# A change to a kernel

A Trainium2 kernel in Tile for eight cores. Each change is traced through the code before it is run; then its result is given, and at the end why.

## The inputs

From the reference program:

~~~python
D_MODEL = 1024
BATCH = 1
SEQ = 512
DEPTH = 1
CHUNK = 64
HEAD_DIM = 64
A_HEADS = 8
A_LEFT_CHUNKS = 8
A_BAND = (A_LEFT_CHUNKS + 1) * CHUNK
A_MAX_REL = 128
B_Q_HEADS = 8
B_KV_HEADS = 2
B_GROUP = B_Q_HEADS // B_KV_HEADS
B_WINDOW = 128
B_BAND_CHUNKS = B_WINDOW // CHUNK
B_BAND = B_BAND_CHUNKS * CHUNK
D_A = A_HEADS * HEAD_DIM
D_BQ = B_Q_HEADS * HEAD_DIM
D_BKV = B_KV_HEADS * HEAD_DIM
N_BRANCH = 2
D_IN = 3 * D_A + D_BQ + 2 * D_BKV + N_BRANCH * D_MODEL
D_FF = ((8 * D_MODEL // 3 + 255) // 256) * 256
ROPE_THETA = 10000.0
RMS_EPS = 1e-6
FFN_RES = 0.5
NEG_INF = -1e30
kernel_name = "hybrid_chunked_relbias_swa_sink_macaron"
_drawn_inputs = setup_float32
def setup_float32(seed: int = 0) -> dict:
    key = jax.random.key(0)
    ks = jax.random.split(key, 16)
    f32 = jnp.float32
    def w(k, shape, fan_in):
        return jax.random.normal(k, shape, f32) * (fan_in ** -0.5)
    def gain(k):
        return 1.0 + 0.02 * jax.random.normal(k, (DEPTH, D_MODEL), f32)
    return {
        "x": jax.random.normal(ks[0], (BATCH, SEQ, D_MODEL), f32),
        "g_ffn1": gain(ks[1]),
        "w_ffn1_gu": w(ks[2], (DEPTH, D_MODEL, 2 * D_FF), D_MODEL),
        "w_ffn1_down": w(ks[3], (DEPTH, D_FF, D_MODEL), D_FF),
        "g_mix": gain(ks[4]),
        "w_in": w(ks[5], (DEPTH, D_MODEL, D_IN), D_MODEL),
        "a_rel_bias": 0.5 * jax.random.normal(ks[6], (DEPTH, A_HEADS, 2 * A_MAX_REL + 1), f32),
        "b_sinks": jax.random.normal(ks[7], (DEPTH, B_Q_HEADS), f32),
        "w_branch_a": w(ks[8], (DEPTH, D_A, D_MODEL), D_A),
        "w_branch_b": w(ks[9], (DEPTH, D_BQ, D_MODEL), D_BQ),
        "w_out": w(ks[10], (DEPTH, D_MODEL, D_MODEL), D_MODEL),
        "g_ffn2": gain(ks[11]),
        "w_ffn2_gu": w(ks[12], (DEPTH, D_MODEL, 2 * D_FF), D_MODEL),
        "w_ffn2_down": w(ks[13], (DEPTH, D_FF, D_MODEL), D_FF),
        "g_final": 1.0 + 0.02 * jax.random.normal(ks[14], (D_MODEL,), f32),
    }
def setup_float32(seed=0):
    import zlib
    import numpy as np
    out = dict(_drawn_inputs(seed))
    spreads = {}
    factors = {'g_ffn1': 6.101, 'g_mix': 8.0, 'b_sinks': 8.0, 'g_ffn2': 7.181, 'g_final': 2.873}
    for name, (base, spread) in spreads.items():
        noise = np.random.default_rng([zlib.crc32(name.encode()), seed]).standard_normal(out[name].shape)
        drawn = base * np.exp(spread * noise) if base else spread * noise
        out[name] = __import__('jax').numpy.asarray(drawn.astype(out[name].dtype))
    for name, factor in factors.items():
        out[name] = (out[name] * factor).astype(out[name].dtype)
    return out
def setup_inputs():
    return {k: jnp.asarray(v).astype(jnp.bfloat16) for k, v in setup_float32(0).items()}
~~~

## The kernel

This version passes the check below.

~~~python
import numpy as np
import concourse.bass as bass
import concourse.tile as tile
from concourse import mybir
BF = mybir.dt.bfloat16
F16 = mybir.dt.float16
F32 = mybir.dt.float32
I32 = mybir.dt.int32
AF = mybir.ActivationFunctionType
AL = mybir.AluOpType
GROUPS = [list(range(8))]
CORES = ("core_a", "core_b", "hbm")
D, S, HB = 1024, 512, 256
FF, FC = 2816, 352
NEG = -1e30
RSQRT_MAGIC = 1597463007.0
PS_SCALE = 1.0 / 16.0
def input_shard_spec():
    return {
        "w_ffn1_down": (None, CORES, None),
        "w_ffn2_down": (None, CORES, None),
        "a_rel_bias": (None, CORES, None),
        "b_sinks": (None, CORES),
        "w_branch_a": (None, None, CORES),
        "w_branch_b": (None, None, CORES),
        "w_out": (None, CORES, None),
    }
TP, TC, TS, TE = 0, 64, 64 + 512, 64 + 1024
def _tables():
    t = np.zeros((128, TE + 32), np.float32)
    for i in range(32):
        t[64 + i + 32, TP + i] = -1.0
        t[64 + i, TP + i + 32] = 1.0
    inv = 10000.0 ** (-np.arange(32, dtype=np.float32) / 32)
    ang = np.arange(512, dtype=np.float32)[None, :] * inv[:, None].astype(np.float32)
    t[64:96, TC:TC + 512] = np.cos(ang)
    t[96:128, TC:TC + 512] = np.cos(ang)
    t[64:96, TS:TS + 512] = np.sin(ang)
    t[96:128, TS:TS + 512] = np.sin(ang)
    for p in range(128):
        t[p, TE + p % 32] = 1.0
    return t.astype(np.float16)
def kernel(tc, ins, outs):
    nc = tc.nc
    out = outs[0]
    x = ins["x"]
    tab_d = nc.inline_tensor(_tables(), name="const_tables")
    with (
        tc.sbuf_pool(name="cst", bufs=1) as cst,
        tc.sbuf_pool(name="big", bufs=1) as big,
        tc.sbuf_pool(name="wk", bufs=2) as wk,
        tc.psum_pool(name="ps", bufs=8) as ps,
        tc.tile_pool(name="dr", bufs=1, space=bass.MemoryType.DRAM) as dr,
    ):
        pid = nc.sync.partition_id()
        def bank(shape=(128, 512), dt=F32):
            return ps.tile(list(shape), dt, name="bk", tag="bk")
        P2 = range(2)
        a2a_src = [[[big.tile([128, 8, 4, 32], F16, name=f"as{s}{h}{p}") for p in P2] for h in P2] for s in range(3)]
        a2a_dst = [[[big.tile([128, 8, 128], F16, name=f"ad{s}{h}{p}") for p in (P2 if s + h < 3 else (0,))] for h in P2] for s in range(3)]
        ag_src = [[[cst.tile([128, 4, 32], F16, name=f"gs{s}{h}{p}") for p in P2] for h in P2] for s in range(2)]
        ag_dst = [[[big.tile([128, 8, 128], F16, name=f"gd{s}{h}{p}") for p in P2] for h in P2] for s in range(2)]
        r_src = [[cst.tile([128, 32], F32, name=f"rs{s}{h}") for h in P2] for s in range(2)]
        r_dst = [[big.tile([128, 8, 32], F32, name=f"rd{s}{h}") for h in P2] for s in range(2)]
        o_src = [cst.tile([128, 256], F16, name=f"os{h}") for h in P2]
        o_dst = [big.tile([128, 8, 256], F16, name=f"od{h}") for h in P2]
        y_src = [cst.tile([128, 256], BF, name=f"ys{h}") for h in P2]
        y_dst = [big.tile([128, 8, 256], BF, name=f"yd{h}") for h in P2]
        tail_dst = [big.tile([128, 8, 64], F16, name=f"adt{p}") for p in P2]
        shared = [t[:] for t in tail_dst] + [t[:] for g in (a2a_dst + ag_dst) for l in g for t in l] + [t[:] for g in (r_dst + [o_dst, y_dst]) for t in g]
        with tc.collective(replica_groups=GROUPS, shared_outs=shared, sems=32) as cc, tc.manual_schedule():
            sem_i = [0]
            def exch(dst, src, **kw):
                sem = cc.sems[sem_i[0]]
                sem_i[0] += 1
                inc = cc.remote_dma_broadcast_einops(dst, src, remote_sem=sem, **kw)
                cc.wait_inc(sem, inc, acquire=[dst])
            gl1 = cst.tile([8, 128], BF, name="gl1")
            gl = cst.tile([24, 128], BF, name="gl")
            sinkb = cst.tile([128, 1], BF, name="sinkb")
            x_sb = [big.tile([128, D], BF, name=f"x{t}") for t in range(4)]
            xr = x[0].rearrange("(t p) d -> p t d", p=128)
            for t in P2:
                nc.scalar.dma_start(out=x_sb[t][:, 0:512], in_=xr[:, t, 0:512])
            nc.scalar.dma_start(out=gl1[:], in_=ins["g_ffn1"][0].rearrange("(k p) -> k p", p=128))
            nc.scalar.preload_act_table(AF.Silu)
            def hold(dma, inst):
                tc.add_manual_dep(dma.ins, inst.ins.name, mybir.DependencyInfo(mybir.DependencyClass.Sync, mybir.DependencyReason.DATA), reason="pace")
            class GU:
                def __init__(self, w, tiles, rest):
                    self.v = w[0].rearrange("(k p) (e f) -> p k e f", p=128, e=2)
                    self.t, self.r = tiles, rest
                def load(self, c, after=None):
                    for e in P2:
                        d = nc.sync.dma_start(out=self.t[c][:, :, e, :], in_=self.v[:, 2 * c:2 * c + 2, e, bass.ds(pid * FC, 256)])
                        if after is not None:
                            hold(d, after)
                def load_rest(self, after=None):
                    for e in P2:
                        d = nc.sync.dma_start(out=self.r[:, :, e, :], in_=self.v[:, :, e, bass.ds(pid * FC + 256, FC - 256)])
                        if after is not None:
                            hold(d, after)
                def w(self, k, e, j, n):
                    if j == 2:
                        return self.r[:, k, e, :]
                    return self.t[k // 2][:, k % 2, e, j * 128:j * 128 + n]
            wdn_t = big.tile([128, 3, D], BF, name="wdn")
            def load_dn(w, after=None):
                wt = wdn_t
                for p in P2:
                    cs = slice(p * 512, p * 512 + 512)
                    for d in (
                        nc.sync.dma_start(out=wt[:, 0:2, cs], in_=w[0, 0:256, cs].rearrange("(k p) n -> p k n", p=128)),
                        nc.sync.dma_start(out=wt[0:96, 2, cs], in_=w[0, 256:352, cs]),
                    ):
                        if after is not None:
                            hold(d, after)
                return wt
            wgu_t = [big.tile([128, 2, 2, 256], BF, name=f"wgu{c}") for c in range(4)]
            wgr_t = big.tile([128, 8, 2, FC - 256], BF, name="wgr")
            w1 = GU(ins["w_ffn1_gu"], wgu_t, wgr_t)
            w2 = GU(ins["w_ffn2_gu"], wgu_t, wgr_t)
            w1.load(0)
            for t in P2:
                nc.sync.dma_start(out=x_sb[t][:, 512:1024], in_=xr[:, t, 512:1024])
            for c in (1, 2, 3):
                w1.load(c)
            w1.load_rest()
            for t in (2, 3):
                nc.sync.dma_start(out=x_sb[t][:], in_=xr[:, t, :])
            wd1 = load_dn(ins["w_ffn1_down"])
            xo = cst.tile([64, D], BF, name="xo")
            xv = x[0].rearrange("(h r i) d -> h r i d", h=2, r=8)
            for h in P2:
                nc.sync.dma_start(out=xo[h * 32:(h + 1) * 32, :], in_=xv[h, bass.ds(pid, 1), :, :])
            for i, nm in enumerate(("g_mix", "g_ffn2")):
                nc.sync.dma_start(out=gl[i * 8:(i + 1) * 8, :], in_=ins[nm][0].rearrange("(k p) -> k p", p=128))
            nc.sync.dma_start(out=gl[16:24, :], in_=ins["g_final"].rearrange("(k p) -> k p", p=128))
            nc.sync.dma_start(out=sinkb[:], in_=ins["b_sinks"][0:1, 0:1].to_broadcast([128, 1]))
            win = [big.tile([128, 8, 128], BF, name=f"win{i}") for i in range(5)]
            wv = ins["w_in"][0].rearrange("(k p) n -> p k n", p=128)
            kvh = pid // 4
            def load_win(i, after=None):
                pieces = {
                    0: ((0, 64, pid * 64), (64, 64, pid * 64 + 1536)),
                    1: ((0, 64, pid * 64 + 512), (64, 64, kvh * 64 + 2048)),
                    2: ((0, 64, pid * 64 + 1024), (64, 64, kvh * 64 + 2176)),
                    3: ((0, 128, pid * 128 + 2304),),
                    4: ((0, 128, pid * 128 + 3328),),
                }[i]
                for off, n, src in pieces:
                    d = nc.sync.dma_start(out=win[i][:, :, off:off + n], in_=wv[:, :, bass.ds(src, n)])
                    if after is not None:
                        hold(d, after)
            load_win(0)
            tab = cst.tile([128, TE + 32], F16, name="tab")
            nc.sync.dma_start(out=tab[:], in_=tab_d[:, :])
            perm = tab[64:128, TP:TP + 64]
            sel = tab[:, TE:TE + 32]
            cos, sin = tab[64:128, TC:TC + 512], tab[64:128, TS:TS + 512]
            rb = ins["a_rel_bias"]
            rext = dr.tile([1, 640], BF, name="rext")
            r0 = rb[0, 0:1, 256:257]
            rx = lambda a, ap: bass.AP(rext[:].tensor, rext[0:1, a:a + 1].offset, ap)
            nc.sync.dma_start(out=rext[:, 0:256], in_=rb[0, 0:1, 1:257])
            nc.sync.dma_start(out=rx(256, [[1, 384], [1, 1]]), in_=bass.AP(r0.tensor, r0.offset, [[0, 384], [1, 1]]))
            btr = cst.tile([128, 512], BF, name="btr")
            identb = cst.tile([128, 128], BF, name="identb")
            ident = cst.tile([128, 128], F16, name="ident")
            identf = cst.tile([128, 128], F32, name="identf")
            ones = cst.tile([128, 128], BF, name="ones")
            onesf = cst.tile([128, 128], F32, name="onesf")
            nc.gpsimd.memset(ones[:], 1.0)
            nc.gpsimd.affine_select(out=identb[:], in_=ones[:], compare_op=AL.is_equal, fill=0.0, base=0, pattern=[[-1, 128]], channel_multiplier=1)
            warm = cst.tile([128, 512], BF, name="warm")
            nc.vector.memset(warm[:], 0.0)
            nc.vector.memset(onesf[:], 1.0)
            nc.vector.tensor_copy(out=ident[:], in_=identb[:])
            nc.vector.tensor_copy(out=identf[:], in_=identb[:])
            maskb = cst.tile([128, 256], BF, name="maskb")
            nc.vector.memset(maskb[:], 0.0)
            nc.vector.memset(maskb[:, 0:64], NEG)
            nc.vector.memset(maskb[64:128, 64:128], NEG)
            nc.vector.memset(maskb[0:64, 192:256], NEG)
            def keep_warm(n):
                t = bank()
                for _ in range(n):
                    nc.tensor.matmul(t[:], warm[:, 0:128], warm[:], start=True, stop=True)
            keep_warm(6)
            gt1 = cst.tile([128, 8], F32, name="gt1")
            gt = cst.tile([128, 24], F32, name="gt")
            def gcol(i, p):
                return gt[:, (i - 1) * 8 + 4 * p:(i - 1) * 8 + 4 * p + 4].unsqueeze(2).to_broadcast([128, 4, 32])
            def rsqrt_steps(y_ap, ss_ap, shape):
                xm = wk.tile(shape, F32, name="xm")
                y = wk.tile(shape, F32, name="ry")
                a = wk.tile(shape, F32, name="ra")
                v = nc.vector
                al = 64.0 / 9.0
                return [
                    lambda: v.tensor_scalar(out=xm[:], in0=ss_ap, scalar1=al / D, scalar2=al * 1e-6, op0=AL.mult, op1=AL.add),
                    lambda: v.tensor_scalar(out=y[:].bitcast(I32), in0=xm[:].bitcast(I32), scalar1=-0.5, scalar2=RSQRT_MAGIC, op0=AL.mult, op1=AL.add),
                    lambda: v.tensor_tensor(out=a[:], in0=y[:], in1=y[:], op=AL.mult),
                    lambda: v.tensor_tensor(out=xm[:], in0=a[:], in1=xm[:], op=AL.mult),
                    lambda: v.scalar_tensor_tensor(out=a[:], in0=xm[:], scalar=-10.0 / 3.0, in1=xm[:], op0=AL.add, op1=AL.mult),
                    lambda: v.scalar_tensor_tensor(out=y_ap, in0=a[:], scalar=5.0, in1=y[:], op0=AL.add, op1=AL.mult),
                ]
            def run(*fs):
                r = None
                for f in fs:
                    r = f()
                return r
            xT = [big.tile([128, 8, HB], F16, name=f"xT{h}") for h in P2]
            Rx = [big.tile([128, HB], F32, name=f"Rx{h}") for h in P2]
            def x_transpose(h, c):
                nb = 4 if h == 0 and c == 0 else 2
                tps = [bank((128, 4 // nb, 256), BF) for _ in range(nb)]
                for j in range(4):
                    for t in P2:
                        k = 4 * c + j
                        nc.tensor.transpose(tps[j % nb][:, j // nb, t * 128:(t + 1) * 128], x_sb[2 * h + t][:, k * 128:(k + 1) * 128], identb[:])
                def ev(j):
                    k = 4 * c + j
                    src = tps[j % nb][:, j // nb, :]
                    if j % 2 == 0:
                        nc.vector.tensor_scalar(out=xT[h][:, k, :], in0=src, scalar1=gt1[:, k:k + 1], scalar2=None, op0=AL.mult)
                    else:
                        nc.scalar.activation(xT[h][:, k, :], src, AF.Copy, scale=gt1[:, k:k + 1])
                return [lambda j=j: ev(j) for j in range(4)]
            def x_squares(h, t, eng=None, c=None):
                if xss[h] is None:
                    xss[h] = wk.tile([128, 4], F32, name="ssx")
                junk = wk.tile([128, D], BF, name="junk", tag="sb")
                cs = slice(0, D) if c is None else slice(c * 512, c * 512 + 512)
                acc = xss[h][:, (0 if c is None else 2 * c) + t:(0 if c is None else 2 * c) + t + 1]
                xa = x_sb[2 * h + t][:, cs]
                if eng is not None:
                    nc.vector.tensor_tensor_reduce(out=junk[:, cs], in0=xa, in1=xa, scale=1.0, scalar=0.0, op0=AL.mult, op1=AL.add, accum_out=acc)
                else:
                    nc.scalar.activation(junk[:, cs], xa, AF.Square, accum_out=acc)
            xss = [None, None]
            def x_newton(h):
                rs = wk.tile([128, 2], F32, name="rsx")
                st = rsqrt_steps(rs[:], xss[h][:, 0:2], [128, 2])
                if h == 0:
                    st.insert(0, lambda: nc.vector.tensor_tensor(out=xss[h][:, 0:2], in0=xss[h][:, 0:2], in1=xss[h][:, 2:4], op=AL.add))
                return rs, st
            def x_diag(rs):
                hi = wk.tile([128, 2, 128], BF, name="dgh")
                lo = wk.tile([128, 2, 128], BF, name="dgl")
                for t in P2:
                    nc.vector.tensor_scalar(out=hi[:, t, :], in0=identb[:], scalar1=rs[:, t:t + 1], scalar2=None, op0=AL.mult)
                for t in P2:
                    nc.vector.scalar_tensor_tensor(out=lo[:, t, :], in0=identb[:], scalar=rs[:, t:t + 1], in1=hi[:, t, :], op0=AL.mult, op1=AL.subtract)
                return hi, lo
            def x_scale_bcast(h, dg):
                rp = bank()
                for i in P2:
                    nc.tensor.matmul(rp[:, 0:256], ones[:], dg[i][:].rearrange("p a b -> p (a b)"), start=i == 0, stop=i == 1)
                if h == 0:
                    nc.vector.tensor_copy(out=Rx[h][:], in_=rp[:, 0:256])
                else:
                    nc.scalar.copy(Rx[h][:], rp[:, 0:256])
            def ffn_mm(wgu, j, e, uT, ks, tile_=None):
                n = min(128, FC - j * 128)
                t = bank() if tile_ is None else tile_
                for k in ks:
                    nc.tensor.matmul(t[0:n, 0:HB], wgu.w(k, e, j, n), uT(k), start=k == 0, stop=k == 7)
                return t
            def act_tile():
                return [wk.tile([128, HB], F16, name=f"act{j}") for j in range(3)]
            def ffn_ev(g, u, j, R, act, sr_eng=None):
                n = min(128, FC - j * 128)
                gn = wk.tile([128, HB], F32, name="gn")
                sg = wk.tile([128, HB], F32, name="sg")
                sr = wk.tile([128, HB], F32, name="sr")
                def f_gn():
                    nc.vector.tensor_tensor(out=gn[0:n], in0=g[0:n, 0:HB], in1=R[0:n], op=AL.mult)
                    nc.scalar.activation(sg[0:n], gn[0:n], AF.Silu)
                def f_sr():
                    (sr_eng or nc.vector).tensor_tensor(out=sr[0:n], in0=sg[0:n], in1=R[0:n], op=AL.mult)
                def f_act():
                    return nc.vector.tensor_tensor(out=act[j][0:n], in0=u[0:n, 0:HB], in1=sr[0:n], op=AL.mult)
                return f_gn, f_sr, f_act
            def send_a2a(s, h, p):
                exch(a2a_dst[s][h][p][:], a2a_src[s][h][p][:].rearrange("p s k i -> p s (k i)"), rearrange="R p S f -> S p R f")
            def ffn_down(s, h, p, wdn, act, weave=(), hook=None, at=8, send=True):
                ts = [bank() for _ in range(4)]
                if p == 0:
                    order = [(kt, j) for kt in range(3) for j in range(4)]
                else:
                    order = [(kt, j) for j in range(4) for kt in range(3)]
                for i, (kt, j) in enumerate(order):
                    if i == at and hook is not None:
                        hook()
                    n = min(128, FC - kt * 128)
                    nc.tensor.matmul(ts[j][:, 0:HB], wdn[0:n, kt, (4 * p + j) * 128:(4 * p + j + 1) * 128], act[kt][0:n], start=kt == 0, stop=kt == 2)
                src = a2a_src[s][h][p]
                weave = list(weave)
                for j in range(4):
                    o, i = src[:, :, j, :], ts[j][:, 0:HB].rearrange("p (s i) -> p s i", s=8)
                    if j % 2:
                        for _ in range(3):
                            if weave:
                                weave.pop(0)()
                        last = nc.vector.tensor_scalar(out=o, in0=i, scalar1=PS_SCALE, scalar2=None, op0=AL.mult)
                    else:
                        nc.scalar.activation(o, i, AF.Copy, scale=PS_SCALE)
                run(*weave)
                if send:
                    send_a2a(s, h, p)
                return last
            hT = [[cst.tile([128, 4, 32], F32, name=f"hT{h}{p}") for p in P2] for h in P2]
            sqs = {}
            def tree(s, h, p, pe=False, eng=None):
                res = 0.5 if s == 1 else 0.5 / PS_SCALE
                r = a2a_dst[s][h][p]
                hf = hT[h][p][:].rearrange("p k i -> p (k i)")
                v = nc.vector
                if pe:
                    t3 = bank()
                    for k in range(8):
                        nc.tensor.matmul(t3[:, 0:128], ident[:], r[:, k, :], start=k == 0, stop=k == 7)
                    steps = []
                else:
                    t1 = wk.tile([128, 4, 128], F16, name="t1")
                    t2 = wk.tile([128, 2, 128], F16, name="t2")
                    t3 = wk.tile([128, 128], F32, name="t3")
                    te = eng or v
                    steps = [
                        lambda: te.tensor_tensor(out=t1[:], in0=r[:, 0:4, :], in1=r[:, 4:8, :], op=AL.add),
                        lambda: te.tensor_tensor(out=t2[:], in0=t1[:, 0:2, :], in1=t1[:, 2:4, :], op=AL.add),
                        lambda: te.tensor_tensor(out=t3[:], in0=t2[:, 0, :], in1=t2[:, 1, :], op=AL.add),
                    ]
                sq = wk.tile([128, 4, 32], BF, name=f"sq{p}")
                sqs[(s, h, p)] = sq
                def f_h():
                    i = v.scalar_tensor_tensor(out=hf, in0=t3[:, 0:128], scalar=res, in1=hf, op0=AL.mult, op1=AL.add)
                    nc.scalar.activation(sq[:].rearrange("p k i -> p (k i)"), hf, AF.Square)
                    return i
                def f_ag():
                    i = v.tensor_tensor(out=ag_src[s][h][p][:], in0=hT[h][p][:], in1=gcol(s + 1, p), op=AL.mult)
                    exch(ag_dst[s][h][p][:], ag_src[s][h][p][:].rearrange("p k i -> p (k i)"), repeat="R p f -> S p R f")
                    return i
                steps.append(f_h)
                if s < 2:
                    steps.append(f_ag)
                return steps
            def sums(s, h):
                ss = bank()
                for k in range(8):
                    nc.tensor.matmul(ss[:, 0:32], ones[:], sqs[(s, h, k // 4)][:, k % 4, :], start=k == 0, stop=k == 7)
                return ss
            def newton(s, h, ss):
                st = rsqrt_steps(r_src[s][h][:], ss[:, 0:32], [128, 32])
                def f_send():
                    i = st[-1]()
                    exch(r_dst[s][h][:], r_src[s][h][:], repeat="R p f -> S p R f")
                    return i
                return st[:-1] + [f_send]
            def R_of(s, h):
                return r_dst[s][h][:].rearrange("p r i -> p (r i)")
            def gathered(s, h):
                return lambda k: ag_dst[s][h][k // 4][:, :, (k % 4) * 32:(k % 4 + 1) * 32]
            QK = [big.tile([128, 2, HB], F16, name=f"QK{h}") for h in P2]
            QKB = [big.tile([128, 2, HB], F16, name=f"QKB{h}") for h in P2]
            V = [big.tile([128, 2, 128], F16, name=f"V{h}") for h in P2]
            gate = [[None, None], [None, None]]
            def w_mm(h, i, t=None, ks=range(8)):
                t = bank() if t is None else t
                u = gathered(0, h)
                for k in ks:
                    nc.tensor.matmul(t[:, 0:HB], win[i][:, k, :], u(k), start=k == 0, stop=k == 7)
                return t
            def qk_ev(h, q, k):
                return [
                    (lambda i=i, t=t: nc.vector.tensor_tensor(out=QK[h][:, i, :], in0=t[:, 0:HB], in1=R_of(0, h), op=AL.mult))
                    for i, t in ((0, q), (1, k))
                ]
            def rope_mul(h):
                hs = slice(h * HB, (h + 1) * HB)
                qc = wk.tile([128, 2, HB], F16, name="qc")
                qs = wk.tile([128, 2, HB], F16, name="qs")
                nc.vector.tensor_tensor(out=qc[64:128], in0=QK[h][64:128], in1=cos[:, hs].unsqueeze(1).to_broadcast([64, 2, HB]), op=AL.mult)
                nc.vector.tensor_tensor(out=qs[64:128], in0=QK[h][64:128], in1=sin[:, hs].unsqueeze(1).to_broadcast([64, 2, HB]), op=AL.mult)
                return qc, qs
            def rope_mm(h, qc, qs, mid):
                t = bank()
                nc.tensor.matmul(t[64:128, :], ident[64:128, 64:128], qc[64:128].rearrange("p a b -> p (a b)"), start=True, stop=False)
                mid()
                nc.tensor.matmul(t[64:128, :], perm, qs[64:128].rearrange("p a b -> p (a b)"), start=False, stop=True)
                nc.scalar.copy(QKB[h][64:128].rearrange("p a b -> p (a b)"), t[64:128, :])
            def v_ev(h, t):
                vts = wk.tile([128, HB], F16, name="vts")
                nc.vector.tensor_tensor(out=vts[:], in0=t[:, 0:HB], in1=R_of(0, h), op=AL.mult)
                return vts
            def v_tr(h, vts):
                vp = bank((128, 2, 128), F16)
                for j in P2:
                    nc.tensor.transpose(vp[:, j, :], vts[:, j * 128:(j + 1) * 128], ident[:])
                nc.scalar.copy(V[h][:], vp[:])
            def gate_ev(h, e, t):
                gn = wk.tile([128, HB], F32, name="gn")
                gt_t = cst.tile([128, HB], F16, name=f"gate{h}{e}")
                nc.vector.tensor_tensor(out=gn[:], in0=t[:, 0:HB], in1=R_of(0, h), op=AL.mult)
                nc.scalar.activation(gt_t[:], gn[:], AF.Tanh, scale=0.5)
                gate[h][e] = gt_t
            nsink = cst.tile([128, 1], F32, name="nsink")
            bt = cst.tile([128, 512], BF, name="bt")
            sbB = [cst.tile([128, 257], F32, name=f"sbB{t}") for t in range(4)]
            def attn_consts():
                nc.vector.tensor_scalar(out=nsink[:], in0=sinkb[:], scalar1=-1.0, scalar2=None, op0=AL.mult)
                for t in range(4):
                    n = 128 if t == 0 else 256
                    nc.vector.tensor_copy(out=sbB[t][:, n:n + 1], in_=nsink[:])
                bl = btr[:, 511:512]
                nc.vector.tensor_scalar(out=bt[:], in0=bass.AP(bl.tensor, bl.offset, [list(bl.ap[0]), [-1, 512]]), scalar1=8.0, scalar2=None, op0=AL.mult)
                nc.vector.memset(bt[0:64, 448:512], NEG)
            class Unit:
                def __init__(self, t, br):
                    self.t, self.br, self.h = t, br, t // 2
                    self.k0 = 0 if br == 0 else max(0, t - 1)
                    self.nk = t + 1 - self.k0
                    self.n = self.nk * 128
                def s(self):
                    src = QK if self.br == 0 else QKB
                    pr = slice(self.br * 64, self.br * 64 + 64)
                    self.sp = bank()
                    qs = slice((self.t % 2) * 128, (self.t % 2) * 128 + 128)
                    kt = self.k0
                    while kt <= self.t:
                        hh = kt // 2
                        ke = min(self.t + 1, 2 * hh + 2)
                        nc.tensor.matmul(self.sp[:, (kt - self.k0) * 128:(ke - self.k0) * 128], src[self.h][pr, 0, qs], src[hh][pr, 1, (kt % 2) * 128:(kt % 2) * 128 + (ke - kt) * 128], start=True, stop=True)
                        kt = ke
                def mx(self):
                    n = self.n
                    self.nm = wk.tile([128, 1], F32, name=f"nm{self.br}")
                    if self.br == 0:
                        self.sb = wk.tile([128, 512], F32, name="sb", tag="sb")
                        b_ap = bt[:, 512 - n:512]
                    else:
                        self.sb = sbB[self.t]
                        b_ap = maskb[:, 256 - n:256]
                    nc.vector.tensor_tensor_reduce(out=self.sb[:, 0:n], in0=self.sp[:, 0:n], in1=b_ap, scale=-0.125, scalar=(3e38 if self.br == 0 else nsink[:]), op0=AL.add, op1=AL.min, accum_out=self.nm[:])
                def ex(self):
                    n = self.n + self.br
                    self.p = wk.tile([128, 513], F16, name=f"p{self.br}")
                    self.sm = wk.tile([128, 1], F32, name=f"sm{self.br}")
                    return nc.scalar.activation(self.p[:, 0:n], self.sb[:, 0:n], AF.Exp, bias=self.nm[:], scale=-1.0, accum_out=self.sm[:])
                def nr(self, pre=None, mid=None):
                    if pre is not None:
                        pre()
                    rc = wk.tile([128, 1], F32, name=f"rc{self.br}")
                    self.pn = wk.tile([128, 512], F16, name=f"pn{self.br}")
                    nc.vector.reciprocal(out=rc[:], in_=self.sm[:])
                    if mid is not None:
                        mid()
                    nc.vector.tensor_scalar(out=self.pn[:, 0:self.n], in0=self.p[:, 0:self.n], scalar1=rc[:], scalar2=None, op0=AL.mult)
                def tr(self, eng):
                    pt = bank((128, 4, 128), F16)
                    for j in range(self.nk):
                        nc.tensor.transpose(pt[:, j, :], self.pn[:, j * 128:(j + 1) * 128], ident[:])
                    self.pts = wk.tile([128, 4, 128], F16, name=f"pts{self.br}")
                    if eng is nc.scalar:
                        eng.copy(self.pts[:, 0:self.nk, :], pt[:, 0:self.nk, :])
                    else:
                        eng.tensor_copy(out=self.pts[:, 0:self.nk, :], in_=pt[:, 0:self.nk, :])
                def pv(self, o, j):
                    pr = slice(self.br * 64, self.br * 64 + 64)
                    tl = self.t % 2
                    kt = self.k0 + j
                    nc.tensor.matmul(o[pr, tl * 128:(tl + 1) * 128], V[kt // 2][:, kt % 2, self.br * 64:self.br * 64 + 64], self.pts[:, j, :], start=j == 0, stop=j == self.nk - 1)
            def pv_all(h):
                o = bank()
                la = [(A[t], j) for t in (2 * h, 2 * h + 1) for j in range(A[t].nk)]
                lb = [(B[t], j) for t in (2 * h, 2 * h + 1) for j in range(B[t].nk)]
                d = max(0, len(la) - len(lb))
                for un, j in la[:d]:
                    un.pv(o, j)
                la = la[d:]
                for i in range(max(len(la), len(lb))):
                    for l in (la, lb):
                        if i < len(l):
                            l[i][0].pv(o, l[i][1])
                return o
            def attn_out(h, o):
                i = nc.scalar.copy(o_src[h][:], o[:, 0:HB])
                exch(o_dst[h][:], o_src[h][:], repeat="R p f -> S p R f")
                return i
            def branch_mm(h, mid=None):
                g = o_dst[h]
                ya, yb = bank(), bank()
                for r in range(8):
                    if r == 4 and mid is not None:
                        mid()
                    nc.tensor.matmul(ya[:, 0:HB], wbr[0:64, r, :], g[0:64, r, :], start=r == 0, stop=r == 7)
                    nc.tensor.matmul(yb[:, 0:HB], wbr[64:128, r, :], g[64:128, r, :], start=r == 0, stop=r == 7)
                ma = wk.tile([128, HB], F16, name="ma")
                mb = wk.tile([128, HB], F16, name="mb")
                mg = wk.tile([128, HB], F16, name="mg")
                return mg, [
                    lambda: nc.vector.scalar_tensor_tensor(out=ma[:], in0=gate[h][0][:], scalar=1.0, in1=ya[:, 0:HB], op0=AL.add, op1=AL.mult),
                    lambda: nc.vector.scalar_tensor_tensor(out=mb[:], in0=gate[h][1][:], scalar=1.0, in1=yb[:, 0:HB], op0=AL.add, op1=AL.mult),
                    lambda: nc.vector.tensor_tensor(out=mg[:], in0=ma[:], in1=mb[:], op=AL.add),
                ]
            def w_out(h, mg):
                tiles = []
                for q in range(4):
                    t = bank((128, 2, HB))
                    for j in P2:
                        nc.tensor.matmul(t[:, j, :], wo[:, (2 * q + j) * 128:(2 * q + j + 1) * 128], mg[:], start=True, stop=True)
                    tiles.append(t)
                done = []
                def ev():
                    p = len(done)
                    src = a2a_src[1][h][p]
                    for q in P2:
                        o = src[:, :, 2 * q:2 * q + 2, :].rearrange("p s j i -> p j s i")
                        i = tiles[2 * p + q][:].rearrange("p j (s i) -> p j s i", s=8)
                        if q:
                            last = nc.vector.tensor_copy(out=o, in_=i)
                        else:
                            nc.scalar.copy(o, i)
                    send_a2a(1, h, p)
                    done.append(last)
                    return last
                return ev
            def final_hg(h, p):
                hg = wk.tile([128, 4, 32], F16, name=f"hgf{p}")
                nc.vector.tensor_tensor(out=hg[:], in0=hT[h][p][:], in1=gcol(3, p), op=AL.mult)
                return hg
            def final_t(tp, p, hg):
                for kk in range(4):
                    k = 4 * p + kk
                    q = k // 2
                    nc.tensor.transpose(tp[32 * q:32 * q + 32, (k % 2) * 128:(k % 2) * 128 + 128], hg[:, kk, :], ident[:], tile_position=(0, 32 * q))
            def final_ss(ss):
                junk = wk.tile([128, 32], F32, name="junk2")
                ssc = wk.tile([128, 1], F32, name="ssc")
                nc.vector.tensor_tensor_reduce(out=junk[:], in0=ss[:, 0:32], in1=sel, scale=1.0, scalar=0.0, op0=AL.mult, op1=AL.add, accum_out=ssc[:])
                return ssc
            def final_o(h, tp, rs):
                nc.vector.tensor_scalar(out=y_src[h][:], in0=tp[:], scalar1=rs[:], scalar2=None, op0=AL.mult)
            def final_send(h):
                n = 128 if h == 0 else 32
                for p in range(128 // n):
                    pr = slice(n * p, n * p + n)
                    exch(y_dst[h][pr], y_src[h][pr], repeat="R p f -> S p R f")
            def store(h, after=None):
                for q in range(4):
                    d = (nc.scalar if h and q % 2 else nc.sync).dma_start(out=out[0, h * HB:(h + 1) * HB, q * 256:(q + 1) * 256].rearrange("(r p) d -> p r d", p=32), in_=y_dst[h][32 * q:32 * q + 32])
                    if after is not None:
                        hold(d, after)
            xh = [(lambda k: xT[0][:, k, :]), (lambda k: xT[1][:, k, :])]
            gt_ps = bank((128, 8), BF)
            nc.tensor.transpose(gt_ps[:], gl1[:], identb[0:8, 0:8])
            nc.vector.tensor_copy(out=gt1[:], in_=gt_ps[:])
            x_squares(0, 0, None, 0)
            x_squares(0, 1, None, 0)
            for ev in x_transpose(0, 0):
                ev()
            gu_ = [[bank(), bank()], [bank(), bank()]]
            def f1_step(c, js=P2):
                for j in js:
                    for e in P2:
                        ffn_mm(w1, j, e, xh[0], (2 * c, 2 * c + 1), gu_[j][e])
            f1_step(0)
            x_squares(0, 0, None, 1)
            x_squares(0, 1, nc.vector, 1)
            rs0, st = x_newton(0)
            evs = x_transpose(0, 1)
            run(*st[0:2], evs[0], evs[1], evs[2], evs[3], *st[2:])
            f1_step(1)
            dg = x_diag(rs0)
            f1_step(2)
            f1_step(3, (0,))
            ffn_mm(w1, 1, 0, xh[0], (6, 7), gu_[1][0])
            x_scale_bcast(0, dg)
            ffn_mm(w1, 1, 1, xh[0], (6, 7), gu_[1][1])
            act = act_tile()
            g = ffn_mm(w1, 2, 0, xh[0], range(8))
            u = ffn_mm(w1, 2, 1, xh[0], range(8))
            gn0, sr0, ac0 = ffn_ev(gu_[0][0], gu_[0][1], 0, Rx[0], act)
            gn1, sr1, ac1 = ffn_ev(gu_[1][0], gu_[1][1], 1, Rx[0], act, nc.gpsimd)
            gn2, sr2, ac2 = ffn_ev(g, u, 2, Rx[0], act)
            run(gn0, gn1, sr0, sr1, gn2, ac0, sr2, ac1, ac2)
            x_squares(1, 0)
            x_squares(1, 1)
            for ev in x_transpose(1, 0) + x_transpose(1, 1):
                ev()
            rs1, st = x_newton(1)
            l0 = ffn_down(0, 0, 0, wd1, act, st)
            dg1 = x_diag(rs1)
            load_win(1, l0)
            nc.sync.dma_start(out=btr[:], in_=rx(0, [[1, 128], [1, 512]]))
            gt_ps = bank((128, 24), BF)
            nc.tensor.transpose(gt_ps[:], gl[:], identb[0:24, 0:24])
            xop = bank((128, 8, 64), BF)
            for k in range(8):
                nc.tensor.transpose(xop[:, k, :], xo[:, k * 128:(k + 1) * 128], identb[0:64, 0:64])
            nc.vector.tensor_copy(out=gt[:], in_=gt_ps[:])
            l1 = ffn_down(0, 0, 1, wd1, act)
            x_scale_bcast(1, dg1)
            for h in P2:
                for p in P2:
                    nc.vector.tensor_copy(out=hT[h][p][:], in_=xop[:, 4 * p:4 * p + 4, h * 32:(h + 1) * 32])
            load_win(2, l1)
            def gu(wgu, j, uT, R, act, mid=None, eng=None):
                g = ffn_mm(wgu, j, 0, uT, range(8))
                r = mid() if mid is not None else None
                u = ffn_mm(wgu, j, 1, uT, range(8))
                return ffn_ev(g, u, j, R, act, eng) + ((r,) if mid is not None else ())
            act = act_tile()
            gn, sr, ac = gu(w1, 0, xh[1], Rx[1], act, None, nc.gpsimd)
            t = tree(0, 0, 0)
            run(t[0], gn, t[1], t[2], sr, t[3], t[4], ac)
            attn_consts()
            identq = cst.tile([128, 128], F32, name="identq")
            epsf = cst.tile([128, 1], F32, name="epsf")
            nhalf = cst.tile([128, 1], F32, name="nhalf")
            nc.gpsimd.memset(nhalf[:], -0.5)
            nc.gpsimd.memset(epsf[:], 4e-6 * PS_SCALE * PS_SCALE)
            nc.gpsimd.tensor_scalar(out=identq[:], in0=identf[:], scalar1=2.0 * PS_SCALE, scalar2=None, op0=AL.mult)
            gn, sr, ac = gu(w1, 1, xh[1], Rx[1], act, None, nc.gpsimd)
            t = tree(0, 0, 1)
            run(t[0], gn, t[1], t[2], sr, t[3])
            hold_a = t[4]()
            ac1 = ac
            gn, sr, ac = gu(w1, 2, xh[1], Rx[1], act)
            q = w_mm(0, 0, None, range(4))
            n = newton(0, 0, sums(0, 0))
            gn()
            ac1()
            nc.scalar.preload_act_table(AF.Exp)
            run(*n[0:3], sr, n[3], ac, n[4])
            n[5]()
            load_win(3, hold_a)
            k = w_mm(0, 1, None, range(4))
            load_win(4, ffn_down(0, 1, 0, wd1, act))
            w_mm(0, 0, q, range(4, 8))
            w_mm(0, 1, k, range(4, 8))
            run(*qk_ev(0, q, k))
            qc, qs = rope_mul(0)
            i = ffn_down(0, 1, 1, wd1, act)
            wbr = big.tile([128, 8, 128], BF, name="wbr")
            wo = big.tile([128, D], BF, name="wo")
            hold(nc.sync.dma_start(out=wbr[0:64, :, :], in_=ins["w_branch_a"][0].rearrange("(r k) n -> k r n", k=64)), i)
            nc.sync.dma_start(out=wbr[64:128, :, :], in_=ins["w_branch_b"][0].rearrange("(r k) n -> k r n", k=64))
            A = [Unit(t, 0) for t in range(4)]
            B = [Unit(t, 1) for t in range(4)]
            rope_mm(0, qc, qs, lambda: run(A[0].s, A[1].s))
            A[0].mx()
            A[0].ex()
            A[1].mx()
            A[1].ex()
            run(*tree(0, 1, 0, True))
            A[0].nr()
            B[0].s()
            B[1].s()
            B[0].mx()
            B[0].ex()
            B[1].mx()
            B[1].ex()
            A[1].nr()
            v = w_mm(0, 2)
            vts = v_ev(0, v)
            i = run(*tree(0, 1, 1, True))
            w2.load(0, i)
            A[0].tr(nc.scalar)
            A[1].tr(nc.scalar)
            v_tr(0, vts)
            B[0].nr()
            B[1].nr()
            ga = w_mm(0, 3, None, range(4))
            nt = newton(0, 1, sums(0, 1))
            run(nt[0])
            B[0].tr(nc.vector)
            B[1].tr(nc.scalar)
            w_mm(0, 3, ga, range(4, 8))
            run(*nt[1:])
            o = pv_all(0)
            i = attn_out(0, o)
            hold(nc.sync.dma_start(out=wo[:], in_=ins["w_out"][0]), i)
            w2.load(1)
            w2.load(2)
            w2.load_rest()
            gate_ev(0, 0, ga)
            q1 = w_mm(1, 0)
            k1 = w_mm(1, 1)
            gb = w_mm(0, 4)
            run(*qk_ev(1, q1, k1))
            gate_ev(0, 1, gb)
            qc, qs = rope_mul(1)
            mg, ops = branch_mm(0)
            rope_mm(1, qc, qs, lambda: run(A[2].s, A[3].s))
            run(*ops)
            A[2].mx()
            v1 = w_mm(1, 2, None, range(4))
            w0 = w_out(0, mg)
            w0()
            A[2].ex()
            w2.load(3, w0())
            A[3].mx()
            A[3].ex()
            B[2].s()
            B[3].s()
            w_mm(1, 2, v1, range(4, 8))
            B[2].mx()
            B[2].ex()
            B[3].mx()
            B[3].ex()
            A[2].nr()
            A[3].nr()
            t0 = tree(1, 0, 0, False, nc.gpsimd)
            run(*t0[0:3])
            ga = w_mm(1, 3)
            gb = w_mm(1, 4, None, range(4))
            t1 = tree(1, 0, 1, True)
            vts = v_ev(1, v1)
            t1[0]()
            B[2].nr(None, t1[1])
            B[3].nr()
            A[2].tr(nc.scalar)
            A[3].tr(nc.scalar)
            v_tr(1, vts)
            w_mm(1, 4, gb, range(4, 8))
            B[2].tr(nc.vector)
            B[3].tr(nc.scalar)
            run(*t0[3:5])
            o = pv_all(1)
            attn_out(1, o)
            act = act_tile()
            uT, R = gathered(1, 0), R_of(1, 0)
            gu0 = [bank(), bank()]
            for k in (4, 5, 6, 7):
                nc.tensor.matmul(gu0[0][:, 0:HB], w2.w(k, 0, 0, 128), uT(k), start=k == 4, stop=False)
            nt = newton(1, 0, sums(1, 0))
            i = run(*nt)
            for k in (4, 5, 6, 7):
                nc.tensor.matmul(gu0[1][:, 0:HB], w2.w(k, 1, 0, 128), uT(k), start=k == 4, stop=False)
            wd2 = load_dn(ins["w_ffn2_down"], i)
            nc.scalar.preload_act_table(AF.Silu)
            gate_ev(1, 0, ga)
            gate_ev(1, 1, gb)
            for e in P2:
                for k in range(4):
                    nc.tensor.matmul(gu0[e][:, 0:HB], w2.w(k, e, 0, 128), uT(k), start=False, stop=k == 3)
            gn, sr, ac = ffn_ev(gu0[0], gu0[1], 0, R, act)
            gn()
            mg, ops = branch_mm(1)
            run(sr, *ops, ac)
            g1 = ffn_mm(w2, 1, 0, uT, range(8))
            w1o = w_out(1, mg)
            gn, sr, ac = ffn_ev(g1, ffn_mm(w2, 1, 1, uT, range(8)), 1, R, act)
            gn()
            w1o()
            w1o()
            run(sr, ac)
            gn, sr, ac = gu(w2, 2, uT, R, act, None, nc.gpsimd)
            t0 = tree(1, 1, 0)
            run(gn, sr, *t0[0:4], ac, t0[4])
            ffn_down(2, 0, 0, wd2, act, (), lambda: run(*tree(1, 1, 1, True)), 8, False)
            ffn_down(2, 0, 1, wd2, act, (), lambda: run(*newton(1, 1, sums(1, 1)), lambda: send_a2a(2, 0, 0)), 3)
            act = act_tile()
            uT, R = gathered(1, 1), R_of(1, 1)
            gn0, sr0, ac0 = gu(w2, 0, uT, R, act, None, nc.gpsimd)
            t0, t1 = tree(2, 0, 0), tree(2, 0, 1)
            run(gn0, sr0, t0[0], t0[1], t1[0])
            gn1, sr1, ac1 = gu(w2, 1, uT, R, act, None, nc.gpsimd)
            run(gn1, sr1, t0[2], t1[1], t0[3], t1[2], t1[3])
            hg0 = final_hg(0, 0)
            ac0()
            hg1 = final_hg(0, 1)
            tp = bank((128, 256), F16)
            def fin0():
                ss = sums(2, 0)
                final_t(tp, 0, hg0)
                return ss
            gn2, sr2, ac2, ss = gu(w2, 2, uT, R, act, fin0)
            final_t(tp, 1, hg1)
            run(gn2, ac1)
            ssc = final_ss(ss)
            ms0 = wk.tile([128, 1], F32, name="ms0")
            rs = wk.tile([128, 1], F32, name="rsf0")
            nc.vector.tensor_scalar(out=ms0[:], in0=ssc[:], scalar1=1.0 / D, scalar2=1e-6, op0=AL.mult, op1=AL.add)
            nc.gpsimd.tensor_tensor(out=rs[:], in0=ms0[:], in1=nhalf[:], op=AL.pow)
            run(sr2, ac2)
            final_o(0, tp, rs)
            final_send(0)
            ffn_down(2, 1, 0, wd2, act)
            src = a2a_src[2][1][1]
            for j in range(4):
                t = bank()
                for kt in range(3):
                    n = min(128, FC - kt * 128)
                    nc.tensor.matmul(t[:, 0:HB], wd2[0:n, kt, (4 + j) * 128:(5 + j) * 128], act[kt][0:n], start=kt == 0, stop=kt == 2)
                i = t[:, 0:HB].rearrange("p (s i) -> p s i", s=8)
                if j % 2:
                    last = nc.scalar.activation(src[:, :, j, :], i, AF.Copy, scale=PS_SCALE)
                else:
                    nc.vector.tensor_scalar(out=src[:, :, j, :], in0=i, scalar1=PS_SCALE, scalar2=None, op0=AL.mult)
                if j % 2:
                    exch(tail_dst[j // 2][:], src[:, :, j - 1:j + 1, :].rearrange("p s k i -> p s (k i)"), rearrange="R p S f -> S p R f")
            nc.scalar.preload_act_table(AF.Sqrt)
            fin = [bank() for _ in range(3)]
            spans = [(0, 4), (4, 2), (6, 2)]
            recv = [a2a_dst[2][1][0], tail_dst[0], tail_dst[1]]
            sqp = [wk.tile([128, n, 32], BF, name=f"sqf{g}") for g, (_, n) in enumerate(spans)]
            hgp = [wk.tile([128, n, 32], F16, name=f"hgt{g}") for g, (_, n) in enumerate(spans)]
            tp = bank((128, 256), F16)
            ssf = bank()
            def fin_res(g):
                k0, n = spans[g]
                nc.tensor.matmul(fin[g][:, 0:32 * n], identq[:], hT[1][k0 // 4][:, k0 % 4:k0 % 4 + n, :].rearrange("p k i -> p (k i)"), start=True, stop=False)
            def fin_sum(g):
                n = spans[g][1]
                for k in range(8):
                    nc.tensor.matmul(fin[g][:, 0:32 * n], ident[:], recv[g][:, k, :], start=False, stop=k == 7)
            def fin_sq(g):
                k0, n = spans[g]
                nc.scalar.activation(sqp[g][:].rearrange("p k i -> p (k i)"), fin[g][:, 0:32 * n], AF.Square)
                gc = gt[:, 16 + k0:16 + k0 + n].unsqueeze(2).to_broadcast([128, n, 32])
                nc.vector.tensor_tensor(out=hgp[g][:], in0=fin[g][:, 0:32 * n].rearrange("p (k i) -> p k i", k=n), in1=gc, op=AL.mult)
            def fin_ss(g):
                k0, n = spans[g]
                for k in range(n):
                    for q in range(4):
                        nc.tensor.matmul(ssf[32 * q:32 * q + 32, 0:1], sqp[g][:, k, :], ones[:, 0:1], start=k0 + k == 0, stop=k0 + k == 7, tile_position=(0, 32 * q))
            def fin_t(g):
                k0, n = spans[g]
                for kk in range(n):
                    k = k0 + kk
                    q = k // 2
                    nc.tensor.transpose(tp[32 * q:32 * q + 32, (k % 2) * 128:(k % 2) * 128 + 128], hgp[g][:, kk, :], ident[:], tile_position=(0, 32 * q))
            for g in range(3):
                fin_res(g)
            keep_warm(1)
            fin_sum(0)
            store(0, last)
            fin_sq(0)
            fin_sum(1)
            fin_sq(1)
            fin_sum(2)
            fin_ss(0)
            fin_ss(1)
            fin_t(0)
            fin_sq(2)
            fin_t(1)
            fin_ss(2)
            fin_t(2)
            sd = wk.tile([128, 1], F32, name="sd")
            rs = wk.tile([128, 1], F32, name="rsf")
            nc.scalar.activation(sd[:], ssf[:, 0:1], AF.Sqrt, scale=1.0 / D, bias=epsf[:])
            nc.vector.reciprocal(out=rs[:], in_=sd[:])
            final_o(1, tp, rs)
            final_send(1)
            store(1)
~~~

## The check

Each version is built for the chip and then run in the instruction-level simulator with its race detector on. The run must end, and the outputs must be finite and agree with the reference within bounds. A version can fail by a data race, a semaphore race, a deadlock, NaN or inf, wrong values, a read of memory that it has not written, or a refusal by the build. The simulator fills memory that was never written with NaN and refuses most reads of bytes that still belong to an earlier tile. Tile gives a tile its slot at its first write; tiles of one tag take their slots in the order in which the code first writes them, while other ready work may be reordered; a deadlock over slots is found when the kernel is built.

## Change 1, to the kernel above

~~~diff
--- before.py
+++ after.py
@@ -748,15 +748,15 @@
                     nc.tensor.matmul(gu0[e][:, 0:HB], w2.w(k, e, 0, 128), uT(k), start=False, stop=k == 3)
             gn, sr, ac = ffn_ev(gu0[0], gu0[1], 0, R, act)
             gn()
+            g1 = ffn_mm(w2, 1, 0, uT, range(8))
             mg, ops = branch_mm(1)
-            run(sr, *ops, ac)
-            g1 = ffn_mm(w2, 1, 0, uT, range(8))
+            u1 = ffn_mm(w2, 1, 1, uT, range(8))
             w1o = w_out(1, mg)
-            gn, sr, ac = ffn_ev(g1, ffn_mm(w2, 1, 1, uT, range(8)), 1, R, act)
-            gn()
+            gn1, sr1, ac1 = ffn_ev(g1, u1, 1, R, act)
+            run(gn1, sr, *ops, ac)
             w1o()
             w1o()
-            run(sr, ac)
+            run(sr1, ac1)
             gn, sr, ac = gu(w2, 2, uT, R, act, None, nc.gpsimd)
             t0 = tree(1, 1, 0)
             run(gn, sr, *t0[0:4], ac, t0[4])
~~~

### Trace

1. The diff has one hunk, after the first `gn()` of the second FFN.
 - `g1 = ffn_mm(w2, 1, 0, ...)` moves ahead of `branch_mm(1)`: one `bk` PSUM bank is taken earlier.
 - `run(sr, *ops, ac)` leaves its place before `g1`. It covers DVE work on `sr`, `ma`, `mb`, `mg` and `act[0]`.
 - `u1` names the second matmul group, now issued before `w_out(1, mg)`.
 - `gn1, sr1, ac1` replace the rebound names. `run(gn1, sr, *ops, ac)` now stands after `w_out(1, mg)`, and `run(sr1, ac1)` closes. No collective semaphore index is touched directly.

2. Names. `sr` and `ac` are still the closures of `ffn_ev(gu0[0], gu0[1], 0, ...)`, because the second call binds `sr1`, `ac1`. So `act[0]` gets gate 0 and `act[1]` gets gate 1, both before `ffn_down(2, 0, 0, wd2, act, ...)`. Pool `wk` has two slots per tag: `gn`, `sg` and `sr` hold one tile for j=0 and one for j=1, and in each tag the j=0 tile is written first. The rebinding loses nothing.

3. Exchange order. `w1o()` twice still calls `send_a2a(1, 1, 0)` and then `send_a2a(1, 1, 1)`, with no `exch` moved between them, so `sem_i` counts as before. The semaphores keep their assignment.

4. Banks when `w_out` starts. Do eight suffice? `gu0[0]` was read by `gn()` and can be released. The `sums(1, 0)` bank is released by newton's first step. Still held: `gu0[1]` (read by `ac`), `g1` (read by `gn1`), `ya`, `yb` (read by `ops`) and `u1` (read by `ac1`), five in all. `w_out` writes four tiles, making nine. The fourth waits for one release. The multiply of `gn1` reads only `g1` and `R`, and `ops[0]` reads only `ya` and `gate[1][0]`; neither needs a `w_out` result, and both are on DVE while `w_out` is on PE. The wait can be met by `g1` or `ya`, so bank pressure by itself makes no cycle.

5. Who writes `mg` before `w_out` reads it? `branch_mm(1)` only creates the tile: `mg = wk.tile([128, HB], F16, name="mg")`, and returns the writes as lambdas. The only writer is the third, `tensor_tensor(out=mg[:], in0=ma[:], in1=mb[:], op=AL.add)`. It runs when `run(..., *ops, ...)` is called.

6. `w_out` is not lazy about its matmuls. Its body runs `for q in range(4)` and `for j in P2`, emitting `nc.tensor.matmul(t[:, j, :], wo[...], mg[:], start=True, stop=True)` at once; only `ev` is deferred. Trip q=0, j=0 reads all 128 x 256 fp16 of `mg`, as do q=1 and the last, q=3, j=1: eight reads.

7. Order in the new text: `mg, ops = branch_mm(1)`, `u1`, `w1o = w_out(1, mg)` with its eight reads, and only then `run(gn1, sr, *ops, ac)` with the write. Could dependency tracking put the write first anyway? Dependencies follow the traced accesses: a later write after an earlier read is a write-after-read edge, which holds the add until the matmuls have finished. No edge makes the matmuls wait for the add. The order is wrong on every schedule.

8. What do the eight matmuls find? A tile receives its slot at its first write, and this `mg` has had none. The `mg` of `branch_mm(0)` is a separate tile and was written by `run(*ops)` before `w_out(0, mg)`. With `bufs=2`, the second `mg` would take the other slot, which no `mg` has filled, or an address that is not yet its own. Either way the bytes read are unwritten or belong to an earlier tile. In the unchanged text `run(sr, *ops, ac)` preceded `w_out(1, mg)` and supplied that write.

9. Remaining places. `g1` and `u1` read `ag_dst[1][0]` and `w2`, which the k=0..7 matmuls of `gu0` already read, so their sources are complete. `branch_mm(1)` still reads `o_dst[1]` after `attn_out(1, o)`, and `gate[1]` is filled by `gate_ev` just above. These close.

10. Weighing. Step 8 is certain on every schedule and is met at the first `w_out(1, mg)` matmul, before any wrong value could reach `a2a_src[1][1]`. The bank count of step 4 resolves. A build that stumbles over a tile read without a slot is the lesser alternative, as a stop or a refusal. The forecast is a read of memory not written, at `mg`.

Verdict before the run: it reads memory that it has not written, or goes out of bounds (chance of passing: 3 in 100).

### Result

The version read memory that it had not written, or went out of bounds.

~~~text
concourse.bass_interp.WorkerFailure: Worker process crashed during simulation: 3 (exit code 1), 6 (exit code 1), 8 (exit code 1)
Worker 3 raised RuntimeError: Attempt to read data for sbuf tensor mg_1229 (id: 263) accessed memory that's uninitialized
(The other workers' errors are in this exception's `raised`, and on stderr.)
~~~

## Trying a fix

Steps 7 and 8 found this fault. Worker 3's `mg_1229` (id 263) is the `mg` of `branch_mm(1)`, read by `w_out(1, mg)` before `ops` writes it. The repair must place `w_out` behind that `run`; the early `g1`, `u1` and `gn1` can stay.

~~~diff
--- before.py
+++ after.py
@@ -752,7 +752,7 @@
             mg, ops = branch_mm(1)
             u1 = ffn_mm(w2, 1, 1, uT, range(8))
-            w1o = w_out(1, mg)
             gn1, sr1, ac1 = ffn_ev(g1, u1, 1, R, act)
             run(gn1, sr, *ops, ac)
+            w1o = w_out(1, mg)
             w1o()
             w1o()
~~~

The add now writes `mg` before the eight `w_out` matmuls read it. Up to `u1` five banks are held: `gu0[1]`, `g1`, `ya`, `yb`, `u1`. The run drains all but `u1`, so the four `w_out` tiles fit. The `gn`, `sg` and `sr` tags hold two tiles each, in order of first write. Exchange order and semaphore indices stay. A hidden second fault is a small risk. Chance of passing: 95 in 100.

The patched version passed the check.

The run confirms that the kernel passes with `w_out(1, mg)` behind the run that writes `mg`; it was not run on a chip. The patch cures the fault and gives up only the change's place for `w_out`; `g1`, `u1` and `gn1` keep theirs. "The repair must place `w_out` behind that `run`" is too strict: `w_out` has to follow the three `ops`, not `ac`. The moves were not tested singly.

## Why change 1 failed

The rule is that dependencies follow the traced accesses: a read traced before the only write gets no edge from it. It comes from the way Tile records each instruction as the code emits it, and a lambda emits nothing until it is called. In the passing kernel, `run(sr, *ops, ac)` stood before `w_out(1, mg)`. The change put the run with `*ops` after it, so the eight matmuls were traced while `mg` had no write. A chip would be harmed too: the matmuls would multiply whatever bytes lie there, and that product would go through `send_a2a(1, h, p)` to all cores (not run).

The trace in hindsight. The forecast was right. Steps 5 to 7 decided it, and they hold. Step 8 left open whether the bytes would be unwritten or an earlier tile's; the message settles it as uninitialized. Step 10's doubt that the build might refuse is settled as well: the build went through and the simulator stopped. Step 4's claim that bank pressure makes no cycle agrees with the build ending.

To carry over. When a change moves a call past helpers that return lambdas, check which instructions each helper emits at once and which only when its lambdas run, and that every tile's writing lambda is run before the first read of that tile is emitted.
